# A change to a kernel

A Trainium2 kernel in raw Bass. Each change is traced through the code before it is run; then its result is given, and at the end why.

## The inputs

From the reference program:

~~~python
D_MODEL = 1024
BATCH = 1
SEQ = 512
DEPTH = 2
N_A_LAYERS = DEPTH // 2
N_B_LAYERS = DEPTH - N_A_LAYERS
HEAD_DIM = 128
GDN_HEADS = 6
GDN_WIDTH = GDN_HEADS * HEAD_DIM
CONV_WIDTH = 4
CHUNK = 64
FOX_HEADS = 6
FOX_WIDTH = FOX_HEADS * HEAD_DIM
Q_BLOCK = 128
MEM_LEN = 256
MEM_HEADS = 4
MEM_HEAD_DIM = 64
MEM_WIDTH = MEM_HEADS * MEM_HEAD_DIM
MIX_WIDTH = GDN_WIDTH + MEM_WIDTH
A_IN_WIDTH = 4 * GDN_WIDTH + 2 * GDN_HEADS + MEM_WIDTH
B_IN_WIDTH = FOX_WIDTH + MEM_WIDTH
KV_WIDTH = 2 * FOX_WIDTH + FOX_HEADS
FFN_HIDDEN = 2816
EPS = 1e-6
NEG_INF = -1e30
kernel_name = "yoco_gdn_fox_macaron_memory"
~~~

The reference program's inputs, by name, type and shape:

~~~text
x: float32 [1, 512, 1024]
mem: float32 [1, 256, 1024]
ffn1_norm: float32 [2, 1024]
ffn1_w_gate_up: float32 [2, 1024, 5632]
ffn1_w_down: float32 [2, 2816, 1024]
mix_norm: float32 [2, 1024]
ffn2_norm: float32 [2, 1024]
ffn2_w_gate_up: float32 [2, 1024, 5632]
ffn2_w_down: float32 [2, 2816, 1024]
gdn_w_in: float32 [1, 1024, 3340]
gdn_conv: float32 [1, 4, 2304]
gdn_A_log: float32 [1, 6]
gdn_dt_bias: float32 [1, 6]
gdn_out_norm: float32 [1, 128]
fox_w_in: float32 [1, 1024, 1024]
w_out: float32 [2, 1024, 1024]
mem_norm: float32 [1024]
mem_w_kv: float32 [2, 1024, 512]
kv_norm: float32 [1024]
kv_w: float32 [1024, 1542]
kv_b_f: float32 [6]
final_norm: float32 [1024]
~~~

## The kernel

This version passes the check below. Parts that the changes do not touch are left out, as marked.

~~~python
import math
from contextlib import ExitStack
import concourse.bass as bass
from concourse import mybir
F32 = mybir.dt.float32
F32R = mybir.dt.float32r
ALU = mybir.AluOpType
ACT = mybir.ActivationFunctionType
AX_X = mybir.AxisListType.X
P = 128
D_MODEL = 1024
SEQ = 512
DEPTH = 2
HEAD = 128
HEADS = 6
WIDTH = HEADS * HEAD
CONV = 4
CHUNK = 64
MEM_LEN = 256
MEM_HEADS = 4
MEM_HEAD = 64
MEM_WIDTH = MEM_HEADS * MEM_HEAD
FFN = 2816
EPS = 1e-6
NEG_INF = -1e30
KT = D_MODEL // P
TT = SEQ // P
MT = MEM_LEN // P
NP = FFN // P
HALF = NP // 2
FULL_UNIT = KT * 2 * P
DOWN_UNIT = HALF * P
ROW_B = 32
G_FFN1, G_MIX, G_FFN2, G_KV, G_FINAL, G_MEM = 0, 2 * KT, 4 * KT, 6 * KT, 7 * KT, 8 * KT
G_OUT = 9 * KT
GAINS = 9 * KT + 1
def unit_plan(phases):
    first_unit, first_group, sizes = {}, {}, []
    group = 0
    for name in phases:
        kind = name.rstrip("0123456789")
        first_unit[name], first_group[name] = len(sizes), group
# ... lines 43 to 70 left out
def build_trunk(nc, mem, x, ffn1_norm, ffn1_gu, ffn1_down, mix_norm, ffn2_norm, ffn2_gu, ffn2_down,
# ... lines 72 to 87 left out
    with ExitStack() as ctx:
        def sem(name):
            return ctx.enter_context(nc.semaphore(name))
        base = (nc.sbuf_base + 63) // 64 * 64
        space = nc.sbuf_usable_end - base - 64
        ctx.enter_context(nc.sbuf_tensor("arena", [P, space // 4], F32))
        cursor = [base]
        def words(shape):
            n = 1
            for s in shape[1:]:
                n *= s
            return (4 * n + 31) // 32 * 32
        def place(name, shape, dtype=F32, at=None):
            where = cursor[0] if at is None else at
            t = nc.alloc_sbuf_tensor_at(name, shape, dtype, offset=where)
            if at is None:
                cursor[0] += words(shape)
            assert where + words(shape) <= nc.sbuf_usable_end
            return t
        class Region:
            def __init__(self, start, size):
                self.next, self.end = start, start + size
            def put(self, name, shape, dtype=F32):
                t = place(name, shape, dtype, at=self.next)
                self.next += words(shape)
                assert self.next <= self.end, name
                return t
# ... lines 115 to 125 left out
        mem_v = place("mem_v", [P, DEPTH, MT, MEM_WIDTH])
        pair_at = cursor[0]
        PAIR_BYTES = 8224
        gate_up = place("gate_up", [P, 2, 2, SEQ])
        cursor[0] = pair_at + PAIR_BYTES
        raw, w_hi, w_lo, slot_at = [], [], [], []
        for s in range(2):
            slot_at.append(cursor[0])
            raw.append(place(f"raw{s}", [P, FULL_UNIT]))
            w_hi.append(place(f"w_hi{s}", [P, FULL_UNIT], F32R))
            w_lo.append(place(f"w_lo{s}", [P, FULL_UNIT], F32R))
        x_at, X_BYTES = cursor[0], 2 * KT * SEQ * 4
        x_hi = place("x_hi", [P, KT, SEQ], F32R)
        x_lo = place("x_lo", [P, KT, SEQ], F32R)
        h_at, H_BYTES = cursor[0], 2 * NP * SEQ * 4
        hid_hi = place("hid_hi", [P, NP, SEQ], F32R)
        hid_lo = place("hid_lo", [P, NP, SEQ], F32R)
        start = Region(h_at, H_BYTES)
        mem_tok = start.put("mem_tok", [P, MT, D_MODEL])
        x_tok = start.put("x_tok", [P, TT, D_MODEL])
# ... lines 146 to 172 left out
        core = Region(slot_at[1], x_at - slot_at[1] + X_BYTES)
# ... lines 174 to 185 left out
        FOX_DEEP = 6
# ... lines 187 to 205 left out
        ps = ctx.enter_context(nc.psum_tensor("ps", [P, 8, SEQ], F32))
        CONSTS = 2
        MIXER_CONSTS, FOX_CONSTS = 28, 2
        releases = {"wout0": 0, "kv0": 1, "wout1": 2}
        N_REL = KT - 1
        SETS = ((4, 6), (0, 2))
        def heads_of(b):
            return ps[:, b:b + 2, :].rearrange("p b n -> p (b n)")[:, 0:WIDTH].rearrange(
                "p (h n) -> p h n", h=HEADS)
        MIX_ORDER = (*range(HEADS, KT), *range(HEADS))
        values_at = ((), (), (0, 1), (2, 3, 4, 5))
        def step_of(p, lv):
            return (p // 2) * 2 * (HEADS - 1) + 2 * (lv - 1) + p % 2
        def pair_cols(p):
            return slice(p * P, (p + 1) * P)
        def over_columns(a, n):
            return a.rearrange("p (h o) -> p h o", o=1).broadcast_to([P, a.shape[1], n])
        def over_heads(a, n=HEADS):
            return a.rearrange("p (o n) -> p o n", o=1).broadcast_to([P, n, a.shape[1]])
        mem_in, gains_in, x_in, conv_in_sem, small_in = (sem(n) for n in (
            "mem_in", "gains_in", "x_in", "conv_w_in", "small_in"))
        consts = sem("consts")
        dve_consts = sem("dve_consts")
        table_tr, tables = sem("table_tr"), sem("tables")
        raw_in = [sem(f"raw_in{s}") for s in range(2)]
        hi_ready, lo_ready = sem("hi_ready"), sem("lo_ready")
        unit_done = sem("unit_done")
        turned = sem("turned")
        evac = sem("evac")
        sq_ready, sum_zero, sum_ready = sem("sq_ready"), sem("sum_zero"), sem("sum_ready")
        sum_done = sem("sum_done")
        rms_ready, rstd_ready = sem("rms_ready"), sem("rstd_ready")
        x_hi_ready, x_ready = sem("x_hi_ready"), sem("x_ready")
        x_free = sem("x_free")
# ... lines 240 to 281 left out
        out_rows = out.rearrange("b (t p) d -> p (b t) d", p=P)
        def blocks(w):
            return w.rearrange("(k p) n -> p k n", p=P)
        ffn_gu = [blocks(w[l]) for l in range(DEPTH) for w in (ffn1_gu, ffn2_gu)]
        ffn_down = [blocks(w[l]) for l in range(DEPTH) for w in (ffn1_down, ffn2_down)]
        def slot(u0):
            return u0 % 2
        def weights_landed(u0, i=0):
            return 32 * (u0 // 2 + 1) + 32 * i
        block = ctx.enter_context(nc.Block())
        @block.sync
        def _(sp):
            def load(u0, parts, i=0):
                if u0 >= 2:
                    sp.wait_ge(lo_ready, u0 - 1 + 2 * i)
                for dst, src in parts:
                    sp.dma_start(dst, src).then_inc(raw_in[slot(u0)], 16)
            def load_cols(u0, w, col, i=0, width=2 * P):
                dst = raw[slot(u0)][:, 0:KT * width].rearrange("p (k n) -> p k n", k=KT)
                half = KT // 2
                load(u0, [(dst[:, a:a + half, :], w[:, a:a + half, bass.ds(col, width)])
                          for a in (0, half)], i)
            def load_gate_up(u0, w, n, i=0):
                dst = raw[slot(u0)][:].rearrange("p (k g n) -> p k g n", k=KT, g=2)
                load(u0, [(dst[:, :, g, :], w[:, :, bass.ds(g * FFN + n, P)]) for g in (0, 1)], i)
            def load_down(u0, w, half, n, i=0):
                dst = raw[slot(u0)][:, 0:DOWN_UNIT].rearrange("p (k n) -> p k n", k=HALF)
                cut = HALF // 2
                load(u0, [(dst[:, a:b, :], w[:, half * HALF + a:half * HALF + b, bass.ds(n, P)])
                          for a, b in ((0, cut), (cut, HALF))], i)
            for name in phases:
                kind, idx = name[:-1], int(name[-1])
                u = first_unit[name]
                if kind == "memtr":
                    sp.dma_start(mem_tok[:], mem_rows).then_inc(mem_in, 16)
                elif kind == "memkv":
                    if idx == 0:
                        sp.wait_ge(x_in, 16 * TT)
                    for n in range(2):
                        load_cols(u + n, blocks(mem_w_kv[idx]), n * MEM_WIDTH)
# ... lines 322 to 324 left out
                    with sp.Fori(0, NP // 2 - 1) as i:
                        for j in range(2):
                            load_gate_up(u + 2 + j, ffn_gu[idx], (2 * i + (2 + j)) * P, i)
                elif kind == "down":
                    with sp.Fori(0, KT) as m:
                        for half in range(2):
                            load_down(u + half, ffn_down[idx], half, m * P, m)
                elif kind == "gdnin":
                    w = blocks(gdn_w_in[0])
                    dst = raw[slot(u)][:, 0:KT * P].rearrange("p (k n) -> p k n", k=KT)
                    a_col = 4 * WIDTH
                    load(u, [(dst[:, :, 0:ROW_B], w[:, :, a_col:a_col + ROW_B]),
                             (dst[:, :, ROW_B:P], w[:, :, a_col + HEADS:a_col + HEADS + P - ROW_B])])
                    for n in range(12):
                        load_cols(u + 1 + n, w, n * 2 * P)
                    load_cols(u + 13, w, 4 * WIDTH + 2 * HEADS)
                elif kind == "foxin":
                    for n in range(4):
                        load_cols(u + n, blocks(fox_w_in[0]), n * 2 * P)
                elif kind == "wout":
                    for n in range(KT // 2):
                        if idx == 0 and n == 1:
                            sp.wait_ge(w_prod, TT)
                        load_cols(u + n, blocks(w_out[idx]), n * 2 * P)
                elif kind == "kv":
                    w = blocks(kv_w)
                    dst = raw[slot(u)][:, 0:KT * P].rearrange("p (k n) -> p k n", k=KT)
                    load(u, [(dst[:, :, 0:HEADS], w[:, :, 2 * WIDTH:2 * WIDTH + HEADS]),
                             (dst[:, :, HEADS:P], w[:, :, 0:P - HEADS])])
                    for n in range(HEADS):
                        load_cols(u + 1 + n, w, n * 2 * P)
                elif kind == "final":
                    for t in range(TT):
                        sp.wait_ge((y_ready, y_ready_odd)[t % 2], t // 2 + 1)
                        sp.dma_start(out_rows[:, t, :], y_tok[:, t, :]).then_inc(out_done, 16)
                    sp.wait_ge(out_done, 16 * TT)
        @block.tensor
        def _(pe):
            def bank_of(g0):
                return 2 * (g0 % 2)
            def bank_free(g0, i=0):
                if g0 >= 2:
                    pe.wait_ge(evac, g0 - 1 + 2 * i)
            def split_products(dst, hi, lo, xh, xl, first, last):
                nc.tensor.matmul(dst, hi, xh, start=first, stop=False)
                nc.tensor.matmul(dst, hi, xl, start=False, stop=False)
                return nc.tensor.matmul(dst, lo, xh, start=False, stop=last)
            def unit(u0, g0, xh, xl, i=0, outs=2, tokens=SEQ, feed=None, ready=x_ready, release=False,
                     order=range(KT)):
                s, width = slot(u0), outs * P
                pe.wait_ge(lo_ready, u0 + 1 + 2 * i)
                bank_free(g0, i)
                for i_c, c in enumerate(order):
                    if feed is not None:
                        pe.wait_ge(ready, feed + i_c + 1)
                    for o in range(outs):
                        at = c * width + o * P
                        last = split_products(ps[:, bank_of(g0) + o, 0:tokens], w_hi[s][:, at:at + P],
                                              w_lo[s][:, at:at + P], xh[:, c, :], xl[:, c, :],
                                              i_c == 0, i_c == KT - 1)
                    if release and i_c < KT - 1:
                        last.then_inc(x_free, 1)
                last.then_inc(unit_done, 1)
            def down_tile(u0, g0, hid_wait=None, i=0):
                for half in range(2):
                    s = slot(u0 + half)
                    pe.wait_ge(lo_ready, u0 + half + 1 + 4 * i)
                    if half == 0:
                        bank_free(g0, i)
                    if hid_wait is not None:
                        pe.wait_ge(hid_ready, hid_wait + (half + 1) * HALF)
                    for c in range(HALF):
                        n = half * HALF + c
                        last = split_products(ps[:, bank_of(g0), :], w_hi[s][:, c * P:(c + 1) * P],
                                              w_lo[s][:, c * P:(c + 1) * P], hid_hi[:, n, :],
                                              hid_lo[:, n, :], n == 0, n == NP - 1)
                    last.then_inc(unit_done, 1)
            def spread_sum(name, tokens=SEQ):
                pe.wait_ge(sum_ready, KT * (sums_before[name] + 1))
                nc.tensor.matmul(ps[:, 4, 0:tokens], ones[:], square_sum[:, 0:tokens],
                                 start=True, stop=True).then_inc(sum_done, 1)
            def memory_attention(idx, qm):
                def scores(hd):
                    t, r0, n = hd // 2, MEM_HEAD * (hd % 2), MEM_HEADS * idx + hd
                    if hd >= 2:
                        pe.wait_ge(ma_exp, n - 1)
                    for i in range(TT):
                        last = nc.tensor.matmul(
                            ps[:, (4, 2)[hd % 2] + i // 2, (i % 2) * MEM_LEN:(i % 2 + 1) * MEM_LEN],
                            qm[r0:r0 + MEM_HEAD, t, i * P:(i + 1) * P],
                            mem_k[r0:r0 + MEM_HEAD, idx, t, :], start=True, stop=True)
                    last.then_inc(ma_score, 1)
# ... lines 417 to 440 left out
            for name in phases:
# ... lines 442 to 528 left out
                elif kind == "gdn":
# ... lines 530 to 536 left out
                    def each_head(dst, lhs, rhs, signal):
                        for hd in range(HEADS):
                            last = nc.tensor.matmul(dst[:, hd, :], lhs(hd), rhs(hd), start=True, stop=True)
                        last.then_inc(signal, 1)
                    def turn_heads(dst, src, signal):
                        for hd in range(HEADS):
                            last = nc.tensor.transpose(dst[:, hd, :], src(hd), ident[:])
                        last.then_inc(signal, 1)
                    def output_sum(p):
                        b0, flat = SETS[p % 2][1], o_sq[p % 2][:].rearrange("p h n -> p (h n)")
                        pe.wait_ge(o_sq_ready, p + 1)
                        nc.tensor.matmul(ps[:, b0, :], ones[:], flat[:, 0:SEQ], start=True, stop=True)
                        nc.tensor.matmul(ps[:, b0 + 1, 0:WIDTH - SEQ], ones[:], flat[:, SEQ:WIDTH],
                                         start=True, stop=True).then_inc(o_sum, 1)
                    def gram_product(p):
                        cs = pair_cols(p)
                        if p >= 2:
                            pe.wait_ge(v_new_ready if p % 2 == 0 else state_ready, 4 * (p // 2))
                        each_head(first[p % 2], lambda hd: k[:, hd, cs], lambda hd: k[:, hd, cs], gram)
                    def turn_keys(p):
                        cs = pair_cols(p)
                        if p >= 2:
                            pe.wait_ge(o_log, p - 1)
                        turn_heads(second[p % 2], lambda hd: k[:, hd, cs], k_turned)
                    def turn_values(p):
                        cs = pair_cols(p)
                        pe.wait_ge(low_ready, p + 1)
                        turn_heads(first[p % 2], lambda hd: v[:, hd, cs], v_turned)
                    def query_product(p):
                        cs = pair_cols(p)
                        pe.wait_ge(k_tok_ready, p + 1)
                        each_head(second[p % 2], lambda hd: k[:, hd, cs], lambda hd: q[:, hd, cs], qk)
                    def spread_g(p):
                        cs = pair_cols(p)
                        pe.wait_ge(v_tok_ready, p + 1)
                        each_head(first[p % 2], lambda hd: pick[0:HEADS, hd, :],
                                  lambda hd: gate_rows[0:HEADS, cs], pair_g)
# ... lines 574 to 687 left out
                    def spread_c(hd):
                        if hd >= 2:
                            pe.wait_ge(fb_ready, TT * (hd - 1))
                        nc.tensor.matmul(ps[:, hd % 2, :], fpick[0:HEADS, hd, :], c_rows[0:HEADS, :],
                                         start=True, stop=True).then_inc(fc_spread, 1)
# ... lines 693 to 734 left out
                    for t in range(TT):
                        last = nc.tensor.matmul(ps[:, 4, t:t + 1], square_sum[:, t * P:(t + 1) * P],
                                                ones[:, 0:1], start=True, stop=True)
                    last.then_inc(sum_done, 1)
        @block.scalar
        def _(act):
            def round_hi(u, i=0):
                if not isinstance(u, int) or u < units:
                    n, s = unit_words[u], slot(u)
                    act.wait_ge(raw_in[s], weights_landed(u, i))
                    if u >= 2:
                        act.wait_ge(unit_done, u - 1 + 2 * i)
                    nc.scalar.activation(w_hi[s][:, 0:n], raw[s][:, 0:n], ACT.Copy).then_inc(hi_ready, 1)
            def feed_hi(dst, src, gain):
                nc.scalar.activation(dst, src, ACT.Copy, scale=gain).then_inc(x_hi_ready, 1)
            def square_free(name, c, i=0):
                done = KT * sums_before[name] + c
                if done >= 2:
                    act.wait_ge(sum_ready, done - 1 + 2 * i)
            def square(name, b, c, src, tokens=SEQ, looped=False):
                if not looped:
                    square_free(name, c)
                nc.scalar.activation(gate_up[:, b, 0, 0:tokens], src, ACT.Square).then_inc(sq_ready, 1)
            def root_mean_square(name, dst, tokens=SEQ):
                act.wait_ge(sum_done, sums_before[name] + 1)
                nc.scalar.activation(dst, ps[:, 4, 0:tokens], ACT.Sqrt, scale=1.0 / D_MODEL,
                                     bias=eps[:, 0:1]).then_inc(rms_ready, 1)
            def memory_attention(idx):
                if idx == 0:
                    act.wait_ge(evac, first_group["gdnin0"] + 14)
                def exponentials(hd):
                    b = hd % 2
                    act.wait_ge(ma_bias, MEM_HEADS * idx + hd + 1)
                    for i in range(TT):
                        last = nc.scalar.activation(
                            mp[b][:, i, :], ps[:, (4, 2)[b] + i // 2, (i % 2) * MEM_LEN:(i % 2 + 1) * MEM_LEN],
                            ACT.Exp, scale=MEM_HEAD ** -0.5, bias=m_stat[:, b, 1, i:i + 1],
                            accum_out=m_stat[:, b, 2, i:i + 1])
                    last.then_inc(ma_exp, 1)
                exponentials(0)
                for hd in range(MEM_HEADS):
# ... lines 776 to 779 left out
                    if hd:
                        act.wait_ge(ma_pv, n)
                    nc.scalar.activation(mpt[:], ps[:, 6:8, :], ACT.Copy).then_inc(ma_copied, 1)
            def mix_memory_hi(qm):
                for t in range(MT):
                    nc.scalar.activation(x_hi[:, HEADS + t, :], qm[:, t, :], ACT.Copy).then_inc(mix_hi, 1)
            for name in phases:
                kind, idx = name[:-1], int(name[-1])
# ... lines 788 to 820 left out
                elif kind == "up":
                    if fed_by[name] != "kv0":
                        root_mean_square(fed_by[name], rstd[:])
                    def step(n, j, i=0):
                        round_hi(u + n + 2, i)
                        act.wait_ge(evac, g + n + 1 + 2 * i)
                        nc.scalar.activation(gate_up[:, j, 0, :], gate_up[:, j, 0, :],
                                             ACT.Silu).then_inc(silu_ready, 1)
                        act.wait_ge(prod_ready, NP * idx + n + 1 + 2 * i)
                        at = n + 2 * i
                        nc.scalar.activation(hid_hi[:, bass.ds(at, 1), :], gate_up[:, j, 0:1, :],
                                             ACT.Copy).then_inc(hid_hi_ready, 1)
                    with act.Fori(0, NP // 2 - 1) as i:
                        for j in range(2):
# ... lines 835 to 838 left out
                    def step(m, j, i=0):
                        for half in range(2):
                            round_hi_4(u + 2 * m + half + 2, i)
                        square_free(name, m, i)
                        act.wait_ge(evac, g + m + 1 + 2 * i)
                        c = m + 2 * i
                        act.wait_ge(tables, 2)
                        if name != last_update:
                            feed_hi(x_hi[:, bass.ds(c, 1), :], h[:, bass.ds(c, 1), :],
                                    gains[:, bass.ds(gain + c, 1)])
                        square(name, j, m, h[:, bass.ds(c, 1), :].rearrange("p a n -> p (a n)"), looped=True)
                    def round_hi_4(w, i):
                        round_hi(w, 2 * i)
# ... lines 852 to 911 left out
                elif kind == "gdn":
                    memory_attention(0)
                    first, second = ([heads_of(s[i]) for s in SETS] for i in range(2))
                    for p0 in range(0, TT, 2):
# ... lines 916 to 921 left out
                        for lv in range(1, HEADS):
                            for p in both:
                                e, n = p % 2, step_of(p, lv)
                                act.wait_ge(inv_turned, n + 1)
                                if n >= 2:
                                    act.wait_ge(y_prod, n - 1)
                                nc.scalar.activation(inv[e][:], first[e], ACT.Copy).then_inc(inv_ready, 1)
                            for p in both:
                                e, n = p % 2, step_of(p, lv)
                                act.wait_ge(y_prod, n + 1)
                                if n >= 2:
                                    act.wait_ge(z_prod, n - 1)
                                nc.scalar.activation(step_y[e][:], first[e], ACT.Copy).then_inc(step_y_ready, 1)
                        for p in both:
                            act.wait_ge(u_prod, p + 1)
                            nc.scalar.activation(v[:, :, pair_cols(p)], first[p % 2], ACT.Copy).then_inc(u_ready, 1)
                        for p in both:
                            e = p % 2
                            act.wait_ge(o_prod, 2 * (p + 1))
                            if p >= 2:
                                act.wait_ge(o_done, p - 1)
                            nc.scalar.activation(o_pair[e][:], second[e], ACT.Copy).then_inc(o_copied, 1)
                            act.wait_ge(o_copied, p + 1)
                            nc.scalar.activation(o_sq[e][:], o_pair[e][:], ACT.Square).then_inc(o_sq_ready, 1)
# ... lines 946 to 955 left out
                elif kind == "wout":
# ... lines 957 to 962 left out
                    for c in range(HEADS):
                        nc.scalar.activation(x_hi[:, c, :], qs[:, c, :], ACT.Copy).then_inc(mix_hi, 1)
                    for n in range(KT // 2):
                        act.wait_ge(evac, g + n + 1)
# ... lines 967 to 978 left out
                elif kind == "kv":
                    root_mean_square(fed_by[name], rstd[:])
                    for n in range(1 + HEADS):
                        if n == HEADS:
                            act.wait_ge(unit_done, u + n + 1)
                            c = KT - 1
                            feed_hi(x_hi[:, c, :], h[:, c, :], gains[:, gain + c:gain + c + 1])
# ... lines 986 to 1007 left out
                elif kind == "fox":
                    memory_attention(1)
                    def bias_of(n):
                        hd, i = divmod(n, TT)
                        if i == 0:
                            act.wait_ge(fc_spread, hd + 1)
                        if n >= 3:
                            act.wait_ge(f_biased, n - 2)
                        nc.scalar.activation(bias_ts[n % 3][:, 0:(i + 1) * P], ps[:, hd % 2, 0:(i + 1) * P],
                                             ACT.Identity, scale=-1.0,
                                             bias=c_cols[:, i, hd:hd + 1]).then_inc(fb_ready, 1)
                    bias_of(0)
                    bias_of(1)
                    for n in range(HEADS * TT + 3):
# ... lines 1022 to 1029 left out
                        if n >= 3:
# ... lines 1031 to 1035 left out
                            nc.scalar.activation(fpt[m % 2][:, 0:(i + 1) * P], ps[:, 6 + m % 2, 0:(i + 1) * P],
                                                 ACT.Copy).then_inc(f_copied, 1)
                elif kind == "final":
                    root_mean_square(last_update, small[:, 4:8], TT)
                    for t in (1, 3):
                        act.wait_ge(y_moved, KT)
                        act.wait_ge(y_scale, 1)
                        nc.scalar.activation(y_tok[:, t, :], y_tok[:, t, :], ACT.Copy,
                                             scale=small[:, 4 + t:5 + t]).then_inc(y_ready_odd, 1)
        @block.vector
        def _(dve):
            def cut_lo(u, i=0):
                if u < units:
                    n, s = unit_words[u], slot(u)
                    dve.wait_ge(hi_ready, u + 1 + 2 * i)
                    nc.vector.tensor_tensor(w_lo[s][:, 0:n], raw[s][:, 0:n],
                                            w_hi[s][:, 0:n].bitcast(F32), ALU.subtract).then_inc(lo_ready, 1)
            def feed_lo(name, dst, src, gain, hi, c, i=0):
                dve.wait_ge(x_hi_ready, KT * feeds_before[name] + c + 1 + 2 * i)
                nc.vector.scalar_tensor_tensor(dst, src, gain, hi.bitcast(F32), op0=ALU.mult,
                                               op1=ALU.subtract).then_inc(x_ready, 1)
            def bank_of(g0):
                return 2 * (g0 % 2)
            def output_scale(p):
                dve.wait_ge(o_inv, p + 1)
                e = p % 2
                nc.vector.scalar_tensor_tensor(o_pair[e][:], o_pair[e][:], gains[:, G_OUT:G_OUT + 1], o_rms[e][:],
                                               op0=ALU.mult, op1=ALU.mult).then_inc(o_scaled, 1)
            def reciprocal_of_rms(name, dst):
                n = sums_before[name] + 1
                dve.wait_ge(rms_ready, n)
                nc.vector.reciprocal(dst, dst).then_inc(rstd_ready, 1)
                dve.wait_ge(rstd_ready, n)
            def scaled(dst, g0, outs, scale, tokens=SEQ, signal=None):
                src = ps[:, bank_of(g0):bank_of(g0) + outs, 0:tokens]
                by = scale.rearrange("p (o n) -> p o n", o=1).broadcast_to([P, outs, tokens])
                nc.vector.tensor_tensor(dst, src, by, ALU.mult).then_inc(evac, 1)
            nc.vector.memset(ones[:], 1.0).then_inc(dve_consts, 1)
            nc.vector.memset(eps[:, 0:1], EPS)
            nc.vector.memset(eps[:, 1:2], -0.5 * math.log(HEAD)).then_inc(dve_consts, 1)
            def times_beta(hd):
                dve.wait_ge(decay_ready, hd + 1)
                nc.vector.tensor_tensor(decay_beta[:, hd, :], ps[:, 5 + 2 * (hd % 2), :], decay[:, hd, :],
                                        ALU.mult).then_inc(decay_beta_ready, 1)
            def memory_attention(idx, qm):
                def negative_max(hd):
                    n, b = MEM_HEADS * idx + hd, hd % 2
                    dve.wait_ge(ma_score, n + 1)
                    bank = (4, 2)[b]
                    src = ps[:, bank:bank + 2, :].rearrange("p b (i m) -> p (b i) m", i=2)
                    nc.vector.tensor_reduce(m_stat[:, b, 0, :], src, AX_X, ALU.max,
                                            negate=True).then_inc(ma_max, 1)
                    dve.wait_ge(ma_max, n + 1)
                    nc.vector.tensor_scalar(m_stat[:, b, 1, :], m_stat[:, b, 0, :], MEM_HEAD ** -0.5, None,
                                            op0=ALU.mult).then_inc(ma_bias, 1)
                def results(hd):
                    r0 = MEM_HEAD * (hd % 2)
                    dve.wait_ge(ma_pv, MEM_HEADS * idx + hd + 1)
                    nc.vector.tensor_copy(qm[r0:r0 + MEM_HEAD, hd // 2, :],
                                          ps[r0:r0 + MEM_HEAD, hd % 2, :]).then_inc(ma_out, 1)
# ... lines 1096 to 1111 left out
            def mix_memory_lo(idx, qm):
                for t in range(MT):
                    dve.wait_ge(mix_hi, KT * idx + t + 1)
                    nc.vector.tensor_tensor(x_lo[:, HEADS + t, :], qm[:, t, :],
                                            x_hi[:, HEADS + t, :].bitcast(F32), ALU.subtract).then_inc(mix_ready, 1)
            for name in phases:
                kind, idx = name[:-1], int(name[-1])
# ... lines 1119 to 1137 left out
                elif kind == "memkv":
                    for n in range(2):
                        if (idx, n) == (0, 0):
                            reciprocal_of_rms("memtr0", rstd_mem[:])
                        dve.wait_ge(unit_done, u + n + 1)
                        dst = mem_k[:, idx] if n == 0 else mem_vt[:, idx]
                        scaled(dst, g + n, 2, rstd_mem[:], MEM_LEN)
# ... lines 1145 to 1160 left out
                elif kind == "up":
# ... lines 1162 to 1166 left out
                    def step(n, j, i=0):
                        dve.wait_ge(unit_done, u + n + 1 + 2 * i)
                        scaled(gate_up[:, j], g + n, 2, rstd[:])
                        cut_lo(u + n + 2, i)
                        dve.wait_ge(hid_hi_ready, NP * idx + n + 1 + 2 * i)
                        at = n + 2 * i
                        nc.vector.tensor_tensor(hid_lo[:, bass.ds(at, 1), :], gate_up[:, j, 0:1, :],
                                                hid_hi[:, bass.ds(at, 1), :].bitcast(F32),
                                                ALU.subtract).then_inc(hid_ready, 1)
                    with dve.Fori(0, NP // 2 - 1) as i:
                        for j in range(2):
# ... lines 1178 to 1180 left out
                elif kind == "down":
                    def step(m, j, i=0):
                        dve.wait_ge(unit_done, u + 2 * m + 1 + 4 * i)
                        cut_lo(u + 2 * m + 2, 2 * i)
                        dve.wait_ge(unit_done, u + 2 * m + 2 + 4 * i)
                        c = m + 2 * i
                        nc.vector.scalar_tensor_tensor(
                            h[:, bass.ds(c, 1), :], ps[:, bank_of(g + m):bank_of(g + m) + 1, :], 0.5,
                            h[:, bass.ds(c, 1), :], op0=ALU.mult, op1=ALU.add).then_inc(evac, 1)
                        if name != last_update:
                            feed_lo(name, x_lo[:, bass.ds(c, 1), :], h[:, bass.ds(c, 1), :],
# ... lines 1192 to 1203 left out
                elif kind == "gdnin":
# ... lines 1205 to 1207 left out
                    def gate_chain():
# ... lines 1209 to 1227 left out
                        nc.vector.tensor_tensor(a.rearrange("h (c t) -> h c t", t=CHUNK),
                                                chunks[:, :, CHUNK - 1:].broadcast_to([HEADS, SEQ // CHUNK, CHUNK]),
                                                chunks, ALU.subtract).then_inc(row_d, 1)
                    def beta_decay_row():
                        dve.wait_ge(row_a, 7)
                        dve.wait_ge(row_d, 7)
                        nc.vector.tensor_tensor(gate_rows[2 * ROW_B:2 * ROW_B + HEADS, :],
                                                gate_rows[ROW_B:ROW_B + HEADS, :],
                                                c_rows[ROW_B:ROW_B + HEADS, :], ALU.mult).then_inc(row_d, 1)
                    for n in range(14):
                        dve.wait_ge(unit_done, u + n + 1)
                        b0 = bank_of(g + n)
                        if n == 0:
# ... lines 1241 to 1279 left out
                        if 8 <= n <= 13:
# ... lines 1281 to 1284 left out
                            nc.vector.tensor_tensor(dst, ps[:, 4 + 2 * (hd % 2), :].rearrange("p (t n) -> p t n", t=TT),
                                                    gate_cols[:, :, 0, hd:hd + 1].broadcast_to([P, TT, P]),
                                                    ALU.subtract).then_inc(diff_step, 1)
                            dve.wait_ge(diff_step, hd + 1)
                            nc.vector.tensor_scalar(decay[:, hd, :], decay[:, hd, :], 0.0, None,
                                                    op0=ALU.min).then_inc(diff_ready, 1)
                elif kind == "gdn":
                    memory_attention(0, q_mem)
                    first, second = ([heads_of(s[i]) for s in SETS] for i in range(2))
                    nc.vector.memset(state[0][:], 0.0).then_inc(state_zero, 1)
                    def col(p, a):
                        return over_columns(gate_cols[:, p, a, 0:HEADS], P)
                    def lower(p):
                        cs = pair_cols(p)
                        dve.wait_ge(gram, p + 1)
                        nc.vector.tensor_tensor(decay_beta[:, :, cs], first[p % 2], decay_beta[:, :, cs],
                                                ALU.mult).then_inc(low_ready, 1)
                    def token_keys(p):
                        e = p % 2
                        dve.wait_ge(k_turned, p + 1)
                        nc.vector.tensor_tensor(k_tail[e][:], second[e], col(p, 3), ALU.mult)
                        if p >= 2:
                            dve.wait_ge(o_sum, p - 1)
                        nc.vector.tensor_tensor(k_rhs[e][:], second[e], col(p, 2), ALU.mult).then_inc(k_tok_ready, 1)
                    def token_values(p):
                        e = p % 2
                        dve.wait_ge(v_turned, p + 1)
                        if p >= 2:
                            dve.wait_ge(o_scaled, p - 1)
                        nc.vector.tensor_tensor(v_rhs[e][:], first[e], col(p, 1), ALU.mult).then_inc(v_tok_ready, 1)
                    def decayed_scores(p):
                        cs = pair_cols(p)
                        dve.wait_ge(qk, p + 1)
                        nc.vector.tensor_tensor(decay[:, :, cs], second[p % 2], decay[:, :, cs],
                                                ALU.mult).then_inc(qk_ready, 1)
# ... lines 1320 to 1472 left out
            def constant(ins):
                made[0] += 1
                ins.then_inc(consts, 1)
                pool.wait_ge(consts, made[0])
# ... lines 1477 to 1479 left out
            def add_square(name, b, c, tokens=SEQ, i=0):
                done = KT * sums_before[name] + c
                pool.wait_ge(sq_ready, done + 1 + 2 * i)
                if done >= 1:
                    pool.wait_ge(sum_ready, done + 2 * i)
                nc.gpsimd.tensor_tensor(square_sum[:, 0:tokens], square_sum[:, 0:tokens],
                                        gate_up[:, b, 0, 0:tokens], ALU.add).then_inc(sum_ready, 1)
            def clear_sum(name):
                n = sums_before[name]
                if n:
                    pool.wait_ge(sum_done, n)
                nc.gpsimd.memset(square_sum[:], 0.0).then_inc(sum_zero, 1)
                pool.wait_ge(sum_zero, n + 1)
# ... lines 1493 to 1499 left out
                    def step(n, j, i=0):
                        pool.wait_ge(silu_ready, NP * idx + n + 1 + 2 * i)
                        nc.gpsimd.tensor_tensor(gate_up[:, j, 0, :], gate_up[:, j, 0, :],
                                                gate_up[:, j, 1, :], ALU.mult).then_inc(prod_ready, 1)
# ... lines 1504 to 1515 left out
                    def constant2(ins):
                        n_made[0] += 1
                        ins.then_inc(mixer_consts, 1)
                        pool.wait_ge(mixer_consts, n_made[0])
                    def keep(dst, compare, base, pattern, multiplier, fill):
                        constant2(nc.gpsimd.affine_select(out=dst, in_=dst, compare_op=compare, fill=fill, base=base,
                                                          pattern=pattern, channel_multiplier=multiplier))
# ... lines 1523 to 1552 left out
                    def gate_output(p):
                        cs = pair_cols(p)
                        pool.wait_ge(o_scaled, p + 1)
                        nc.gpsimd.tensor_tensor(q[:, :, cs], o_pair[p % 2][:], z[:, :, cs], ALU.mult).then_inc(o_done, 1)
# ... lines 1557 to 1618 left out
_INS = ["mem", "x", "ffn1_norm", "ffn1_w_gate_up", "ffn1_w_down", "mix_norm", "ffn2_norm",
# ... lines 1620 to 1622 left out
PHASES = ["memtr0", "xtr0", "memkv0", "memkv1", "memvtr0", "up0", "down0", "gdnin0", "gdn0", "wout0",
          "up1", "down1", "kv0", "up2", "down2", "foxin0", "fox0", "wout1", "up3", "down3", "final0"]
def kernel(**inputs):
# ... lines 1626 to 1630 left out
    for name in _INS:
        a = np.ascontiguousarray(inputs[name])
        arrays[f"in_{name}"] = a
        args.append(nc.dram_tensor(f"in_{name}", a.shape, mybir.dt.from_np(a.dtype), kind="ExternalInput").ap())
    kv_spill = nc.dram_tensor("kv_spill", (P, 2 * HEADS, SEQ), F32, kind="Internal").ap()
    out = nc.dram_tensor("out_0", (1, SEQ, D_MODEL), F32, kind="ExternalOutput").ap()
# ... lines 1637 to 1640 left out
~~~

## The check

Each version is built for the chip and then run in the instruction-level simulator with its race detector on. The run must end, and the outputs must be finite and agree with the reference within bounds. A version can fail by a data race, a semaphore race, a deadlock, NaN or inf, wrong values, a read of memory that it has not written, or a refusal by the build. The simulator fills memory that was never written with NaN and refuses most reads of bytes that still belong to an earlier tile. The race detector takes semaphore waits and drains, with what follows from them, as order. Queue order serves between TensorE's matmuls and transposes, except in the row-tile case below; on another engine it does not order a compute instruction's write after an earlier compute instruction's read, whatever the distance. It also counts as data races, when nothing orders them, two engines on one PSUM bank and 32-partition quadrant, reads included; two matmuls from different row tiles of one tiling mode into one bank and quadrant; and two Pool instructions in which different Q7 cores both read or both write the same 16 partitions, the cores being counted from each operand's start partition. A wait on an engine's compute instruction covers its earlier compute instructions. Most reads of SBUF or PSUM bytes last written under another tensor's name are refused, padding included.

## Change 1, to the kernel above

~~~diff
--- before.py
+++ after.py
@@ -30,6 +30,7 @@
 HALF = NP // 2
 FULL_UNIT = KT * 2 * P
 DOWN_UNIT = HALF * P
+SPLIT = {FULL_UNIT: FULL_UNIT // 2, DOWN_UNIT: HALF // 2 * P, KT * P: KT * P // 2}
 ROW_B = 32
 G_FFN1, G_MIX, G_FFN2, G_KV, G_FINAL, G_MEM = 0, 2 * KT, 4 * KT, 6 * KT, 7 * KT, 8 * KT
 G_OUT = 9 * KT
@@ -132,8 +133,9 @@
         for s in range(2):
             slot_at.append(cursor[0])
             raw.append(place(f"raw{s}", [P, FULL_UNIT]))
+            w_lo.append(place(f"w_lo{s}", [P, FULL_UNIT], F32R, at=slot_at[s]))
             w_hi.append(place(f"w_hi{s}", [P, FULL_UNIT], F32R))
-            w_lo.append(place(f"w_lo{s}", [P, FULL_UNIT], F32R))
+        cursor[0] += 8192
         x_at, X_BYTES = cursor[0], 2 * KT * SEQ * 4
         x_hi = place("x_hi", [P, KT, SEQ], F32R)
         x_lo = place("x_lo", [P, KT, SEQ], F32R)
@@ -227,7 +229,8 @@
         consts = sem("consts")
         dve_consts = sem("dve_consts")
         table_tr, tables = sem("table_tr"), sem("tables")
-        raw_in = [sem(f"raw_in{s}") for s in range(2)]
+        raw_in = [[sem(f"raw_in{s}_{half}") for half in range(2)] for s in range(2)]
+        half_used = sem("half_used")
         hi_ready, lo_ready = sem("hi_ready"), sem("lo_ready")
         unit_done = sem("unit_done")
         turned = sem("turned")
@@ -288,27 +291,35 @@
             return u0 % 2
         def weights_landed(u0, i=0):
             return 32 * (u0 // 2 + 1) + 32 * i
+        def half_of(n, half):
+            return (slice(0, SPLIT[n]), slice(SPLIT[n], n))[half]
         block = ctx.enter_context(nc.Block())
         @block.sync
         def _(sp):
-            def load(u0, parts, i=0):
+            def load(u0, half, parts, i=0):
                 if u0 >= 2:
-                    sp.wait_ge(lo_ready, u0 - 1 + 2 * i)
+                    sp.wait_ge((half_used, unit_done)[half], u0 - 1 + 2 * i)
                 for dst, src in parts:
-                    sp.dma_start(dst, src).then_inc(raw_in[slot(u0)], 16)
+                    sp.dma_start(dst, src).then_inc(raw_in[slot(u0)][half], 16)
             def load_cols(u0, w, col, i=0, width=2 * P):
                 dst = raw[slot(u0)][:, 0:KT * width].rearrange("p (k n) -> p k n", k=KT)
-                half = KT // 2
-                load(u0, [(dst[:, a:a + half, :], w[:, a:a + half, bass.ds(col, width)])
-                          for a in (0, half)], i)
+                for half in range(2):
+                    k0 = half * KT // 2
+                    load(u0, half, [(dst[:, k:k + 2, :], w[:, k:k + 2, bass.ds(col, width)]) for k in (k0, k0 + 2)], i)
             def load_gate_up(u0, w, n, i=0):
                 dst = raw[slot(u0)][:].rearrange("p (k g n) -> p k g n", k=KT, g=2)
-                load(u0, [(dst[:, :, g, :], w[:, :, bass.ds(g * FFN + n, P)]) for g in (0, 1)], i)
-            def load_down(u0, w, half, n, i=0):
+                for half in range(2):
+                    ks = slice(half * KT // 2, (half + 1) * KT // 2)
+                    load(u0, half, [(dst[:, ks, g, :], w[:, ks, bass.ds(g * FFN + n, P)]) for g in (0, 1)], i)
+            def load_down(u0, w, part, n, i=0):
                 dst = raw[slot(u0)][:, 0:DOWN_UNIT].rearrange("p (k n) -> p k n", k=HALF)
-                cut = HALF // 2
-                load(u0, [(dst[:, a:b, :], w[:, half * HALF + a:half * HALF + b, bass.ds(n, P)])
-                          for a, b in ((0, cut), (cut, HALF))], i)
+                for half, cuts in enumerate(((0, 3, 5), (5, 8, HALF))):
+                    load(u0, half, [(dst[:, a:b, :], w[:, part * HALF + a:part * HALF + b, bass.ds(n, P)])
+                                    for a, b in zip(cuts, cuts[1:])], i)
+            def load_rows(u0, parts):
+                for half in range(2):
+                    ks = slice(half * KT // 2, (half + 1) * KT // 2)
+                    load(u0, half, [(dst[:, ks, :], src[:, ks, :]) for dst, src in parts])
             for name in phases:
                 kind, idx = name[:-1], int(name[-1])
                 u = first_unit[name]
@@ -333,8 +344,8 @@
                     w = blocks(gdn_w_in[0])
                     dst = raw[slot(u)][:, 0:KT * P].rearrange("p (k n) -> p k n", k=KT)
                     a_col = 4 * WIDTH
-                    load(u, [(dst[:, :, 0:ROW_B], w[:, :, a_col:a_col + ROW_B]),
-                             (dst[:, :, ROW_B:P], w[:, :, a_col + HEADS:a_col + HEADS + P - ROW_B])])
+                    load_rows(u, [(dst[:, :, 0:ROW_B], w[:, :, a_col:a_col + ROW_B]),
+                                  (dst[:, :, ROW_B:P], w[:, :, a_col + HEADS:a_col + HEADS + P - ROW_B])])
                     for n in range(12):
                         load_cols(u + 1 + n, w, n * 2 * P)
                     load_cols(u + 13, w, 4 * WIDTH + 2 * HEADS)
@@ -349,8 +360,8 @@
                 elif kind == "kv":
                     w = blocks(kv_w)
                     dst = raw[slot(u)][:, 0:KT * P].rearrange("p (k n) -> p k n", k=KT)
-                    load(u, [(dst[:, :, 0:HEADS], w[:, :, 2 * WIDTH:2 * WIDTH + HEADS]),
-                             (dst[:, :, HEADS:P], w[:, :, 0:P - HEADS])])
+                    load_rows(u, [(dst[:, :, 0:HEADS], w[:, :, 2 * WIDTH:2 * WIDTH + HEADS]),
+                                  (dst[:, :, HEADS:P], w[:, :, 0:P - HEADS])])
                     for n in range(HEADS):
                         load_cols(u + 1 + n, w, n * 2 * P)
                 elif kind == "final":
@@ -372,9 +383,11 @@
             def unit(u0, g0, xh, xl, i=0, outs=2, tokens=SEQ, feed=None, ready=x_ready, release=False,
                      order=range(KT)):
                 s, width = slot(u0), outs * P
-                pe.wait_ge(lo_ready, u0 + 1 + 2 * i)
+                pe.wait_ge(lo_ready, 2 * u0 + (1 if order == range(KT) else 2) + 4 * i)
                 bank_free(g0, i)
                 for i_c, c in enumerate(order):
+                    if i_c == KT // 2 and order == range(KT):
+                        pe.wait_ge(lo_ready, 2 * u0 + 2 + 4 * i)
                     if feed is not None:
                         pe.wait_ge(ready, feed + i_c + 1)
                     for o in range(outs):
@@ -382,22 +395,28 @@
                         last = split_products(ps[:, bank_of(g0) + o, 0:tokens], w_hi[s][:, at:at + P],
                                               w_lo[s][:, at:at + P], xh[:, c, :], xl[:, c, :],
                                               i_c == 0, i_c == KT - 1)
+                        if (c, o) == (KT // 2, 0):
+                            last.then_inc(half_used, 1)
                     if release and i_c < KT - 1:
                         last.then_inc(x_free, 1)
                 last.then_inc(unit_done, 1)
             def down_tile(u0, g0, hid_wait=None, i=0):
                 for half in range(2):
                     s = slot(u0 + half)
-                    pe.wait_ge(lo_ready, u0 + half + 1 + 4 * i)
+                    pe.wait_ge(lo_ready, 2 * (u0 + half) + 1 + 8 * i)
                     if half == 0:
                         bank_free(g0, i)
                     if hid_wait is not None:
                         pe.wait_ge(hid_ready, hid_wait + (half + 1) * HALF)
                     for c in range(HALF):
                         n = half * HALF + c
+                        if c == HALF // 2:
+                            pe.wait_ge(lo_ready, 2 * (u0 + half) + 2 + 8 * i)
                         last = split_products(ps[:, bank_of(g0), :], w_hi[s][:, c * P:(c + 1) * P],
                                               w_lo[s][:, c * P:(c + 1) * P], hid_hi[:, n, :],
                                               hid_lo[:, n, :], n == 0, n == NP - 1)
+                        if c == HALF // 2:
+                            last.then_inc(half_used, 1)
                     last.then_inc(unit_done, 1)
             def spread_sum(name, tokens=SEQ):
                 pe.wait_ge(sum_ready, KT * (sums_before[name] + 1))
@@ -741,10 +760,10 @@
             def round_hi(u, i=0):
                 if not isinstance(u, int) or u < units:
                     n, s = unit_words[u], slot(u)
-                    act.wait_ge(raw_in[s], weights_landed(u, i))
-                    if u >= 2:
-                        act.wait_ge(unit_done, u - 1 + 2 * i)
-                    nc.scalar.activation(w_hi[s][:, 0:n], raw[s][:, 0:n], ACT.Copy).then_inc(hi_ready, 1)
+                    for half in range(2):
+                        part = half_of(n, half)
+                        act.wait_ge(raw_in[s][half], weights_landed(u, i))
+                        nc.scalar.activation(w_hi[s][:, part], raw[s][:, part], ACT.Copy).then_inc(hi_ready, 1)
             def feed_hi(dst, src, gain):
                 nc.scalar.activation(dst, src, ACT.Copy, scale=gain).then_inc(x_hi_ready, 1)
             def square_free(name, c, i=0):
@@ -1047,9 +1066,11 @@
             def cut_lo(u, i=0):
                 if u < units:
                     n, s = unit_words[u], slot(u)
-                    dve.wait_ge(hi_ready, u + 1 + 2 * i)
-                    nc.vector.tensor_tensor(w_lo[s][:, 0:n], raw[s][:, 0:n],
-                                            w_hi[s][:, 0:n].bitcast(F32), ALU.subtract).then_inc(lo_ready, 1)
+                    for half in range(2):
+                        part = half_of(n, half)
+                        dve.wait_ge(hi_ready, 2 * u + half + 1 + 4 * i)
+                        nc.vector.tensor_tensor(w_lo[s][:, part], raw[s][:, part],
+                                                w_hi[s][:, part].bitcast(F32), ALU.subtract).then_inc(lo_ready, 1)
             def feed_lo(name, dst, src, gain, hi, c, i=0):
                 dve.wait_ge(x_hi_ready, KT * feeds_before[name] + c + 1 + 2 * i)
                 nc.vector.scalar_tensor_tensor(dst, src, gain, hi.bitcast(F32), op0=ALU.mult,
~~~

### Trace

1. Hunks in order.
- `SPLIT`: maps 2048 → 1024, 1408 → 640, 1024 → 512 words.
- Placement: `w_lo{s}` goes to `slot_at[s]`, over `raw{s}`; `cursor[0] += 8192` follows the loop.
- Semaphores: `raw_in` becomes 2x2 and `half_used` is new.
- `load` takes a half and waits on `half_used` or `unit_done` in place of `lo_ready`. `load_cols`, `load_gate_up`, `load_down` and the new `load_rows` issue by halves.
- PE: `unit` and `down_tile` wait on a doubled `lo_ready` and increment `half_used`.
- ACT: `round_hi` is halved and its `unit_done` wait removed.
- DVE: `cut_lo` is halved.

2. Layout. A slot took 3 x 8192 = 24576 bytes and now takes 16384. `core` starts at `slot_at[1]` and ends at `x_at + X_BYTES`. Before, `x_at - slot_at[1]` was 24576; now it is 16384 + 8192 = 24576. The region keeps its size, and everything after it moves down by 8192 bytes. There is no space risk.

3. Do the DMA halves match the compute halves?
- `load_cols`: k 0..3 at width 256 is words 0..1023, matching 1024.
- `load_gate_up`: ks 0:4 with g and n is also 4 x 256 = 1024.
- `load_down`: cuts 0, 3, 5 give 5 x 128 = 640, and 5, 8, 11 end at 1408; `SPLIT` gives 11 // 2 * 128 = 640.
- `load_rows`: 4 x 128 = 512 words, with columns 0:32 and 32:128 for gates, and 0:6 and 6:128 for kv. All 128 columns are written.

Each half gets exactly two DMAs, so 32 counts, and `weights_landed` stays 32 * (u // 2 + 1) per half semaphore. `unit_plan` is partly left out. The loaders printed use only these three sizes, so a missing key in `SPLIT` is not indicated.

4. Is `half_used` incremented exactly once per unit, and late enough? In `unit` it is on the third product at c = 4, o = 0. With `range(KT)`, c 0..3 with both outputs came before. With `MIX_ORDER` the sequence is 6, 7, 0, 1, 2, 3, 4, 5, so c 0..3 precede c = 4 there too. In `down_tile`, c = 5 follows c 0..4, and each half tile is one unit. After unit v the value is v + 1. Load of u0 waits for u0 - 1, which is unit u0 - 2 in the same slot. MATMULs complete in program order by the Trainium skill's TensorE page, so this increment covers the earlier reads.

5. Can one matmul receive two increments? With `outs=1`, the instruction at c = 4 would also carry `x_free` if `release` were set. The release calls are in left-out lines. ACT's kv code waits for the unit at `n == HEADS` before c = 7, which points at the last, two-output unit as the releasing one. With two outputs, `half_used` sits on o = 0 and `x_free` on o = 1. `unit_done` falls on c = 7, or c = 5 for the mix order, never c = 4; in `down_tile` it falls on c = 10.

6. `lo_ready` arithmetic. DVE increments it twice per unit: after unit v half 0 the value is 2v + 1, after half 1 it is 2v + 2. `unit` waits 2*u0 + 1 + 4i, then 2*u0 + 2 + 4i at i_c = 4, the first read of half 1. For up at u0 = 4, i = 0: 9, then 10. At i = 5 the true unit is 14: 29 = 9 + 20. The mix order starts with c = 6 and waits for 2*u0 + 2 at once. In `down_tile` an i step is four units, so 8i; the second-half wait stands before c = 5. `cut_lo(…, 2 * i)` gives 4 * 2i = 8i against `hi_ready`, which also rises by 8 per trip. The last trips follow the same linear form.

7. Loop forms of the load. For down, `load_down(u + half, …, m)` waits u0 - 1 + 2m; each m consumes two units. ACT calls `round_hi(w, 2 * i)`, giving 32 * 2i = 64i, two units per slot per trip. These agree.

8. Does the DMA overwrite bytes still in use? Raw half 0 now holds `w_lo` half 0. Its readers are PE c 0..3, covered by `half_used`. DVE and ACT finished earlier: PE waited for `lo_ready`, and DVE for `hi_ready`. Half 1's readers are PE up to the end, covered by `unit_done`. The old `lo_ready` wait would have been too early for the alias, but it is replaced on both halves.

9. `round_hi` lost `act.wait_ge(unit_done, u - 1 + 2 * i)`. Can it overwrite `w_hi` while PE reads? For half 0: PE c = 4 → `half_used` → SP wait → DMA → `raw_in[s][0]` → ACT write. For half 1 the chain runs through `unit_done` and `raw_in[s][1]`. Both are semaphore chains. After both halves ACT has everything the removed wait gave, so later ACT writes keep their cover.

10. `cut_lo` writes `w_lo` over `raw` in the same instruction. DVE reads raw half h as last written by the DMA under `raw`, and writes the identical element range. ACT's read of that half is ended by `hi_ready` 2u + h + 1. Operand and result advance together at the same addresses; `tensor_tensor` has no two-port mode by the Trainium skill's VectorE page, so no second-half stream writes ahead. PE reads only columns written under `w_lo`. The next raw read follows a full DMA of that half under `raw`, so no wrong-name read appears.

11. Semaphore race on `raw_in`? The increments of unit u + 2 on half h start after PE has used unit u, which follows ACT's wait for u. A full 32 must arrive for each count, so no partial of a later DMA fills it.

12. Deadlock? Half 1 of unit u + 2 needs `unit_done` of u. The old `round_hi(u + 2)` needed the same before rounding, so ACT and DVE gain no requirement. SP now stalls later. Its printed queue between loads holds only `x_in`, `w_prod` and the final output; lines 322 to 324 are unseen. `w_prod` is waited for only before the second `wout0` load, as before. No cycle shows.

13. Slot 1 and `core`. Up and down take 22 and 16 units, so gdnin starts at 4 + 38 = 42 and its last unit is 55, in slot 1; wout0 unit 57 is in slot 1 and waits for `w_prod`. The first 8192 bytes of slot 1 are now read by PE until unit 55 ends, whereas DVE's cut used to be the last reader. A core writer guarded only by that cut would now be early. ACT's `memory_attention` waits for `evac` of group + 14, and DVE reaches `state[0]` after `unit_done` of the last unit. Pool's guards and the core placements are in left-out lines, so this is not settled by sight.

14. Weighing. The printed chains close for every half and loop form. The riskiest new access is the DMA into `raw` over a live `w_lo`, closed by `sp.wait_ge((half_used, unit_done)[half], u0 - 1 + 2 * i)`. What remains is an unseen user of `lo_ready` or an early core writer; no printed line shows one. The forecast is a pass.

Verdict before the run: it passes the check (chance of passing: 83 in 100).

### Result

The version failed with a data race.

~~~text
RaceCondition: Single-core race (core 0)
WRITE(raw1_65) without proper synchronization with prior op READ(w_lo1_66) which is PE instruction #1824, but this WRITE is only synchronized with PE instructions through #1821. The current op is SDMA packets on HWDGE queue of SP (qSPDynamicHW) engines 0,1,2,3,4,5,6,7,8,9,10,11,12,13,14,15 (#174 on engine 0).
Prior Instruction I-1752 :  PE Matmult out=[dt.float32@ps_set+1024:[[4096, 128], [1, 512]]] in=[dt.float32r@hid_hi_70_set+8704:[[11264, 128], [1, 512]], dt.float32r@w_lo1_66_set+768:[[2048, 128], [1, 128]]] start_tensor_calc=False stop_tensor_calc=False tile_size=(128, 128) tile_position=(0, 0) 
Current Instruction I-311 :  SP DMACopy out=[dt.float32@raw1_65_set+512:[[2048, 128], [256, 2], [1, 256]]] in=[dt.float32@in_gdn_w_in_set+855040:[[3340, 128], [427520, 2], [1, 256]]] queue=qSPDynamicHW mode=Copy oob_is_err=True cce_op=AluOpType.bypass single_packet=False ant_dge_precooked=True  update:S[raw_in1_0]+=16
  F
~~~

## Trying a fix

The refused write is SP's second part of half 0 of `gdnin0` unit 43, words 512 to 1023 of `raw1`. The prior reader, PE #1824, reads `w_lo1` words 768 to 895. Its `hid_hi` offset 8704 is 17 * 512, so it is c = 6 of the second half of the last down tile, unit 41. `down_tile` increments `half_used` at c = 5, after which c = 6 and 7 still read below word 1024. #1821 is that c = 5 product. The changed wait in `load` assumes equal splits, but `SPLIT` gives 640 for unit 41 and 1024 for unit 43. The 512-word split before a 1024-word one has the same gap. A repair must wait for `unit_done` whenever the new half 0 passes the old split; `load` covers every such boundary and keeps the early reload elsewhere.

~~~diff
--- before.py
+++ after.py
@@ -299,5 +299,6 @@
             def load(u0, half, parts, i=0):
                 if u0 >= 2:
-                    sp.wait_ge((half_used, unit_done)[half], u0 - 1 + 2 * i)
+                    early = half == 0 and SPLIT[unit_words[u0]] <= SPLIT[unit_words[u0 - 2]]
+                    sp.wait_ge(half_used if early else unit_done, u0 - 1 + 2 * i)
                 for dst, src in parts:
                     sp.dma_start(dst, src).then_inc(raw_in[slot(u0)][half], 16)
~~~

At 640 to 1024 and 512 to 1024, half 0 now waits for the whole former unit; other loads keep their wait. Both semaphores count one per unit, so `u0 - 1 + 2 * i` holds, and each loop body's split is no larger than that of either predecessor. The old `round_hi` already needed this `unit_done`, so no new cycle shows. A core writer or `lo_ready` user in left-out lines may still be a hidden second fault; a pass is likelier. Chance of passing: 77 in 100.

The patched version passed the check.

The passed check confirms the cure in the simulator; the patched version was not run on a chip. Half 0 now waits for the whole former unit where its split is larger: two loads each at `gdnin0`, `kv0` and `foxin0`. Those give up their early reload; the others keep it. Waiting for `unit_done` is not the only repair, as "must" suggests: a release after the last product of the old unit that reads below the end of the new half 0 would order the load as well. The 512-to-1024 boundaries were not tested alone. `round_hi` needs no separate wait, since its order follows through the load.

## Why change 1 failed

The deciding rule, that a write after another engine's read needs a semaphore, is the checker's. Before the change `raw` and `w_lo` had separate bytes, so the load's `lo_ready` wait covered the last reader of `raw`, DVE's cut. ACT's `unit_done` wait kept `w_hi` until PE had finished, and DVE's write of `w_lo` followed it through `hi_ready`. On a chip nothing orders this DMA behind those matmuls either, so weights could be overwritten; whether they would be in time was not run.

The trace in hindsight. Step 8 went wrong: "Its readers are PE c 0..3, covered by `half_used`." In a down unit they are c 0..4, and the cover holds only where the new unit's half 0 is no larger than the old one's. The bytes freed were taken from the old unit and the bytes written from the new one, as if both had one size. Step 3 had the numbers 1024, 640 and 512, but compared each unit's DMA halves only with its own compute halves. Step 13 placed `gdnin0` at unit 42, so 41 → 43 was one subtraction away.

Step 9 fails with it: ACT's half-0 write of `w_hi` in unit 43 also covers words 768..1023 that PE reads at c = 6 and 7. The removed `unit_done` wait had protected that buffer. In the patched version the longer wait in `load` protects it again. Step 10's "PE reads only columns written under `w_lo`" rests on the same missing order: unit 43's DMA could put `raw` words where c = 6 and 7 of unit 41 still read.

The `KT * P` case was missed too. Unit 42 increments at c = 4, having read words 0..639, and unit 44 then loads words 0..1023 of slot 0. `kv0` repeats this. Step 4 counted the increments correctly but not the words they free. Step 14 repeats the error of steps 8 and 9 in "The printed chains close for every half and loop form". Step 13's doubt about `core` concerns left-out lines; the patched version passed with that placement unchanged.

To carry over. When a buffer is released in parts and successive occupants differ in size, compare the words that the old occupant has finished at the release with the words that each write for the next occupant covers, at every change of size.
